# A change to a kernel

A Trainium2 kernel in Tile for eight cores. Each change is traced through the code before it is run; then its result is given, and at the end why.

## The inputs

From the reference program:

~~~python
D_MODEL = 1024
BATCH = 1
SEQ = 1024
DEPTH = 1
GRID_W = 64
NA_WIDTH = D_MODEL // 2
NA_HEADS = 8
NA_HEAD_DIM = NA_WIDTH // NA_HEADS
WIN_ROWS_MAX = 8
WIN_COLS = 16
POOL_WIDTH = D_MODEL - NA_WIDTH
POOL_WINDOWS = (2, 4, 8, 16)
POOL_GROUPS = len(POOL_WINDOWS)
POOL_GROUP_DIM = POOL_WIDTH // POOL_GROUPS
MIX_WIDTH = NA_WIDTH + POOL_WIDTH
IN_WIDTH = 3 * NA_WIDTH + POOL_WIDTH
D_FF = -(-8 * D_MODEL // (3 * 256)) * 256
EPS = 1e-6
kernel_name = "hybrid_neighbourhood_attn_multiscale_pool_block"
_drawn_inputs = setup_float32
def setup_float32(seed: int = 0) -> dict:
    key = jax.random.key(0)
    ks = jax.random.split(key, 14)
    f32 = jnp.float32
    nrm = lambda k, shape, fan_in: jax.random.normal(k, shape, f32) * fan_in ** -0.5
    gain = lambda k, shape: 1.0 + 0.02 * jax.random.normal(k, shape, f32)
    return {
        "x": jax.random.normal(ks[0], (BATCH, SEQ, D_MODEL), f32),
        "norm1_g": gain(ks[1], (DEPTH, D_MODEL)),
        "w_in": nrm(ks[2], (DEPTH, D_MODEL, IN_WIDTH), D_MODEL),
        "q_norm_g": gain(ks[3], (DEPTH, NA_HEAD_DIM)),
        "k_norm_g": gain(ks[4], (DEPTH, NA_HEAD_DIM)),
        "rpb": 0.1 * jax.random.normal(ks[5], (DEPTH, NA_HEADS, 2 * WIN_ROWS_MAX - 1, 2 * WIN_COLS - 1), f32),
        "w_pool": nrm(ks[6], (DEPTH, POOL_GROUPS, POOL_GROUP_DIM, POOL_GROUP_DIM), POOL_GROUP_DIM),
        "pool_scale": gain(ks[7], (DEPTH, POOL_WIDTH)),
        "w_out": nrm(ks[8], (DEPTH, MIX_WIDTH, D_MODEL), MIX_WIDTH),
        "norm2_g": gain(ks[9], (DEPTH, D_MODEL)),
        "w_gate": nrm(ks[10], (DEPTH, D_MODEL, D_FF), D_MODEL),
        "w_up": nrm(ks[11], (DEPTH, D_MODEL, D_FF), D_MODEL),
        "w_down": nrm(ks[12], (DEPTH, D_FF, D_MODEL), D_FF),
    }
def setup_float32(seed=0):
    import zlib
    import numpy as np
    out = dict(_drawn_inputs(seed))
    spreads = {}
    factors = {'norm1_g': 4.401,
     'q_norm_g': 8.0,
     'k_norm_g': 8.0,
     'rpb': 17.868,
     'pool_scale': 4.978,
     'norm2_g': 12.57}
    for name, (base, spread) in spreads.items():
        noise = np.random.default_rng([zlib.crc32(name.encode()), seed]).standard_normal(out[name].shape)
        drawn = base * np.exp(spread * noise) if base else spread * noise
        out[name] = __import__('jax').numpy.asarray(drawn.astype(out[name].dtype))
    for name, factor in factors.items():
        out[name] = (out[name] * factor).astype(out[name].dtype)
    return out
def setup_inputs():
    return {k: jnp.asarray(v).astype(jnp.bfloat16) for k, v in setup_float32(0).items()}
~~~

## The kernel

This version passes the check below. Lines that stand in the diff are not repeated here, as marked.

~~~python
import numpy as np
import ml_dtypes
from concourse import mybir
import concourse.bass as bass
from concourse.libnrt import PhysicalAddress, get_dma_mask_from_physical, logical_to_physical_core_id
BF = mybir.dt.bfloat16
F32 = mybir.dt.float32
ALU = mybir.AluOpType
ACTF = mybir.ActivationFunctionType
POOL_ENG = mybir.EngineType.Pool
# ... lines 11 to 16 stand in the diff
G4 = ("core_a", "core_b")
def input_shard_spec():
    return {
        "rpb": (None, G4, None, None),
        "w_pool": (None, G4, None, None),
        "pool_scale": (None, G4),
        "w_gate": (None, None, "hbm"),
        "w_up": (None, None, "hbm"),
        "w_down": (None, "hbm", None),
    }
def _slot_block(s, k):
    if s == 0:
        return (7, 0, 1, 2, 3, 4)[k]
    return (0, 7, 6, 5, 4, 3)[k]
def _tokens(b):
    r = np.arange(16)[:, None]
    i = np.arange(8)[None, :]
    return (r * 64 + 8 * b + i).reshape(-1)
def _tables():
    t = np.arange(1024)
    row_start = np.clip(np.arange(16) - 4, 0, 8)
    col_start = np.clip(np.arange(64) - 8, 0, 48)
    r, c = t // 64, t % 64
    rv = (r[None, :] >= row_start[r][:, None]) & (r[None, :] < row_start[r][:, None] + 8)
    cv = (c[None, :] >= col_start[c][:, None]) & (c[None, :] < col_start[c][:, None] + 16)
    mask = np.where(rv & cv, 0.0, BIG)
    out = np.zeros((8, 128, 1408), np.float32)
    for g, w in enumerate((2, 4, 8, 16)):
        lo, hi = np.clip(t - w // 2, 0, 1024), np.clip(t + w // 2, 0, 1024)
        band = ((t[:, None] >= lo[None, :]) & (t[:, None] < hi[None, :])) / (hi - lo)[None, :]
        band = band - np.eye(1024)
        for s in range(2):
            tok = [_tokens(_slot_block(s, k)) for k in range(6)]
            sub = lambda a, b: band[np.ix_(tok[a], tok[b])]
            mats = [sub(0, 1), sub(1, 1), sub(2, 1), sub(1, 2), sub(2, 2), sub(3, 2)]
            for j in (2, 3, 4):
                assert np.array_equal(sub(j - 1, j), mats[3])
                assert np.array_equal(sub(j, j), mats[4])
                assert np.array_equal(sub(j + 1, j), mats[5])
            msk = lambda a, b: mask[np.ix_(tok[b], tok[a])]
            inner = [msk(1, 2), msk(2, 2), msk(3, 2)]
            for j in (2, 3, 4):
                for d in range(3):
                    assert np.array_equal(msk(j - 1 + d, j), inner[d])
            edge = [msk(1, 1), msk(2, 1)]
            out[2 * g + s] = np.concatenate(mats + inner + edge, axis=1)
    return out.astype(ml_dtypes.bfloat16)
def kernel(tc, ins, outs):
    nc = tc.nc
    out = outs[0]
    x = ins["x"][0]
    tab_d = nc.inline_tensor(_tables(), name="tables")
    def partner_send(cc, dst, src, sem):
        for arm in tc.SwitchCoreId([POOL_ENG], n=128):
            pa = PhysicalAddress.from_phys(logical_to_physical_core_id(arm.logical ^ 1), node_id=arm.node_id_4)
            cc.remote_dma(dst, src, remote_sem=sem, pid=pa.pnc, routing_id=pa.rid, dma_engine_mask=0xFFFF)
    with (
        tc.sbuf_pool(name="const", bufs=1) as cp,
        tc.sbuf_pool(name="work", bufs=2) as wk,
        tc.psum_pool(name="big", bufs=3) as pbig,
        tc.psum_pool(name="tr", bufs=2) as ptr,
        tc.psum_pool(name="mid", bufs=1) as pmid,
        tc.psum_pool(name="xo", bufs=2) as pxo,
    ):
        pid = nc.sync.partition_id()
# ... lines 82 to 89 stand in the diff
                                base=0, pattern=[[-1, 128]], channel_multiplier=1)
        mhalf = cp.tile([128, 8], F32, name="mhalf")
        nc.vector.memset(mhalf[:], -0.5)
        gains = cp.tile([16, 128], BF, name="gains")
        nc.scalar.dma_start(out=gains[0:8, :], in_=ins["norm1_g"][0].rearrange("(c p) -> c p", p=128))
        nc.scalar.dma_start(out=gains[8:16, :], in_=ins["norm2_g"][0].rearrange("(c p) -> c p", p=128))
        gains3 = cp.tile([3, 128], BF, name="gains3")
        for n, name in enumerate(("q_norm_g", "k_norm_g")):
            nc.scalar.dma_start(out=gains3[n:n + 1, :].rearrange("o (t d) -> o t d", t=2),
                                in_=ins[name][0:1].unsqueeze(1).to_broadcast([1, 2, 64]))
        nc.scalar.dma_start(out=gains3[2:3, :], in_=ins["pool_scale"][0:1])
        wpool = cp.tile([128, 128], BF, name="wpool")
        zn = cp.tile([120, 2, 24], BF, name="zn")
        rpb = ins["rpb"][0]
        for h in range(2):
            win_ap = rpb[h]
            src = bass.AP(tensor=win_ap.tensor, offset=win_ap.offset, ap=[[1, 8], [31, 15], [1, 24]])
            nc.gpsimd.dma_start(out=zn[:, h, :], in_=src)
        nc.gpsimd.dma_start(out=wpool[:], in_=ins["w_pool"][0, 0])
        xv = x.rearrange("(r b i) d -> r b i d", r=16, b=8)
        wv = ins["w_in"][0].rearrange("(c p) (f g n) -> p f c g n", p=128, f=4, g=4)
        xs = cp.tile([128, 4, 1024], BF, name="xs")
        win = cp.tile([128, 4, 8, 128], BF, name="win")
        tab = cp.tile([128, 1408], BF, name="tab")
        xres = cp.tile([128, 1024], BF, name="xres")
        def load_x(j):
            blk = nc.s_assert_within((j - 1) + hlf * (9 - 2 * j), 0, 7)
# ... lines 117 to 131 stand in the diff
            if len(chain) >= DEPTH:
                tc.add_manual_dep(one, chain[-DEPTH].name, SYNC)
            chain.append(one)
        prefetch(xres[:], x[bass.ds(pid * 128, 128)])
        wout = cp.tile([128, 8, 1024], BF, name="wout")
        wo_d = ins["w_out"][0].rearrange("(c p) d -> p c d", p=128)
        for c in (4, 5, 6, 7, 0, 1, 2, 3):
            prefetch(wout[:, c], wo_d[:, c])
        wg = cp.tile([128, 8, 1408], BF, name="wg")
        wu = cp.tile([128, 8, 1408], BF, name="wu")
        wd = cp.tile([128, 11, 1024], BF, name="wd")
        wg_d = ins["w_gate"][0].rearrange("(c p) f -> p c f", p=128)
        wu_d = ins["w_up"][0].rearrange("(c p) f -> p c f", p=128)
        wd_d = ins["w_down"][0].rearrange("(c p) d -> p c d", p=128)
        for a, b in ((0, 512), (512, 1024), (1024, 1408)):
            for c in range(0, 8, 2):
                prefetch(wg[:, c:c + 2, a:b], wg_d[:, c:c + 2, a:b])
                prefetch(wu[:, c:c + 2, a:b], wu_d[:, c:c + 2, a:b])
        for c in range(11):
            prefetch(wd[:, c], wd_d[:, c])
        gath = [cp.tile([128, 8, w], BF, name=f"gath{n}") for n, w in enumerate(PIECES)]
        sel = cp.tile([120, 31, 8], BF, name="sel")
# ... lines 154 to 170 stand in the diff
        gqk = cp.tile([128, 4], F32, name="gqk")
        zs = cp.tile([120, 2, 24], BF, name="zs")
        bint = cp.tile([128, 2, 384], BF, name="bint")
        bedge = cp.tile([128, 2, 256], BF, name="bedge")
        sndp = cp.tile([128, 8, 64], BF, name="sndp")
        rcvp = cp.tile([128, 8, 64], BF, name="rcvp")
        snda = cp.tile([128, 8, 64], BF, name="snda")
# ... lines 178 to 194 stand in the diff
            nc.vector.tensor_scalar(msx[:, 0, sl], ssx[:, sl], EPS, None, op0=ALU.add)
            nc.vector.tensor_scalar(msx[:, 1, sl], ssx[:, sl], EPS, EPS, op0=ALU.add, op1=ALU.mult)
# ... lines 197 to 212 stand in the diff
        def norm_apply(ps, rs):
            nb = wk.tile([128, 256], BF, name="nb")
            nc.vector.tensor_tensor(heads(nb[:]), heads(ps[:]), pairs(rs[:]).unsqueeze(3).to_broadcast([128, 2, 2, 64]), op=ALU.mult)
            return nb
        def norm_turn(nb):
            tp = ptr.tile([128, 8, 128], BF, name="tr")
# ... lines 219 to 310 stand in the diff
                    nc.tensor.matmul(bv[:, :, kr, :], lhsT=sel[:, 15 - kr:31 - kr].rearrange("p a b -> p (a b)"),
# ... lines 312 to 334 stand in the diff
            nc.vector.tensor_tensor_reduce(sb[:, 0:nk], sp[:, 0:nk], bias, op0=ALU.add, op1=ALU.min,
                                           scale=1.0, scalar=3e38, accum_out=mn[:])
            pb = wk.tile([128, 384], BF, name="pb")
            nc.scalar.activation(pb[:, 0:nk], sb[:, 0:nk], ACTF.Exp, scale=-1.0, bias=mn[:])
            st[u] = (keys, pb)
        def turn(u):
            keys, pb = st[u]
            nk = len(keys)
            tp = ptr.tile([128, 8, 128], BF, name="tr")
# ... lines 344 to 477 stand in the diff
                gus[f] = pbig.tile([128, 2, 2, 128], F32, name="big")
            gu = gus[f]
# ... lines 480 to 496 stand in the diff
        pso = cp.tile([128, 1024], BF, name="pso")
        psr = cp.tile([128, 1024], BF, name="psr")
        for n in range(2):
            dp = pbig.tile([128, 512], F32, name="big")
            for f in range(11):
                nc.tensor.matmul(dp[:], lhsT=act[:, f, 1], rhs=wd[:, f, n * 512:(n + 1) * 512], start=(f == 0), stop=(f == 10))
            nc.scalar.copy(pso[:, n * 512:(n + 1) * 512], dp[:])
        with tc.collective(replica_groups=GROUPS, stream="c5", shared_outs=[psr[:]], sems=1) as cc:
# ... lines 505 to 521 stand in the diff
                    node = arm.node_id_4
                    mine = arm.logical % 8
                    home = logical_to_physical_core_id(arm.logical - mine)
                    me = logical_to_physical_core_id(arm.logical)
                    pa = PhysicalAddress.from_phys(home, node_id=node)
                    mask = get_dma_mask_from_physical(me, home)
                    if mine:
                        cc.remote_dma(every[:, mine], every[:, 0], remote_sem=sem, pid=pa.pnc, routing_id=pa.rid, dma_engine_mask=mask)
                    else:
                        cc.wait_entry_barrier(synchronizes=[])
                        total = sum(bin(get_dma_mask_from_physical(logical_to_physical_core_id(arm.logical + r), home)).count("1")
                                    for r in range(1, 8))
                        cc.wait_inc(sem, total, acquire=[every[:, 1:8]])
            nc.sync.dma_start(out=odst[:, :, cs], in_=every[:])
~~~

## The check

Each version is built for the chip and then run in the instruction-level simulator with its race detector on. The run must end, and the outputs must be finite and agree with the reference within bounds. A version can fail by a data race, a semaphore race, a deadlock, NaN or inf, wrong values, a read of memory that it has not written, or a refusal by the build. The simulator fills memory that was never written with NaN and refuses most reads of bytes that still belong to an earlier tile. Tile gives a tile its slot at its first write; tiles of one tag take their slots in the order in which the code first writes them, while other ready work may be reordered; a deadlock over slots is found when the kernel is built.

## Change 1, to the kernel above

~~~diff
--- before.py
+++ after.py
@@ -11,6 +11,7 @@
 GROUPS = [list(range(8))]
 EPS = 1e-6
 DEPTH = 2
+ON_DVE = (2, 6)
 PIECES = (256, 256, 256, 256)
 SYNC = mybir.DependencyInfo(mybir.DependencyClass.Sync, mybir.DependencyReason.DATA)
 BIG = 1e30
@@ -82,8 +83,10 @@
         grp = nc.s_assert_within(pid >> 1, 0, 3)
         hlf = pid & 1
         vpid = nc.vector.partition_id()
-        vh = nc.s_assert_within((vpid & 1) * 16, 0, 16)
-        vn = nc.s_assert_within(((vpid + 1) & 1) * 16, 0, 16)
+        one = vpid & 1
+        vh = nc.s_assert_within(one * 16, 0, 16)
+        vn = nc.s_assert_within(16 - one * 16, 0, 16)
+        jpos = {j: nc.s_assert_within((j - 1) + one * (5 - 2 * j), 0, 3) for j in (1, 2, 3, 4)}
         ident = cp.tile([128, 128], BF, name="ident")
         nc.gpsimd.memset(ident[:], 1.0)
         nc.gpsimd.affine_select(out=ident[:], in_=ident[:], compare_op=ALU.is_equal, fill=0.0,
@@ -117,15 +120,17 @@
             nc.sync.dma_start(out=xs[:, j - 1], in_=xv[:, bass.ds(blk, 1)])
         def load_w(f):
             nc.sync.dma_start(out=win[:, f], in_=wv[:, f, :, bass.ds(grp, 1), :])
+        tab_row = tab_d[bass.ds(pid, 1)]
+        load_x(1)
+        load_x(2)
+        load_w(1)
+        load_w(0)
+        load_x(3)
+        nc.sync.dma_start(out=tab[:, 768:1408], in_=tab_row[:, :, 768:1408])
+        load_w(2)
         load_x(4)
-        load_w(1)
-        load_x(1)
-        load_w(2)
         load_w(3)
-        load_x(2)
-        load_x(3)
-        load_w(0)
-        nc.sync.dma_start(out=tab[:], in_=tab_d[bass.ds(pid, 1)])
+        nc.sync.dma_start(out=tab[:, 0:768], in_=tab_row[:, :, 0:768])
         chain = []
         def prefetch(out_ap, in_ap):
             one = nc.sync.dma_start(out=out_ap, in_=in_ap).ins
@@ -154,17 +159,23 @@
         nc.gpsimd.memset(sel[:], -1.0)
         nc.gpsimd.affine_select(out=sel[:], in_=sel[:], compare_op=ALU.is_equal, fill=0.0, base=-127,
                                 pattern=[[1, 31], [15, 8]], channel_multiplier=1)
-        act1 = cp.tile([128, 4 * 128 + 130 + 4 * 128 + 3 * 130], BF, name="act1")
-        V = {4: act1[:, 512:642], **{j: act1[:, 1154 + 130 * (j - 1):1154 + 130 * j] for j in (1, 2, 3)}}
-        U = {j: act1[:, 642 + 128 * n:642 + 128 * (n + 1)] for n, j in enumerate((4, 1, 2, 3))}
-        for j in (1, 2, 3, 4):
-            nc.gpsimd.memset(V[j].rearrange("p (h d) -> p h d", h=2)[:, :, 64:65], 1.0)
-        exs = act1[:, 384:898]
-        exr = cp.tile([128, 514], BF, name="exr")
+        perm = cp.tile([128, 128], BF, name="perm")
+        permf = cp.tile([128, 128], F32, name="permf")
+        swap = lambda t: t.rearrange("p (r s c) -> p s r c", r=2, s=2)
+        nc.gpsimd.tensor_copy(swap(perm[:]), ident[:].rearrange("p (s r c) -> p s r c", r=2, s=2))
+        nc.gpsimd.tensor_copy(permf[:], perm[:])
+        ones = cp.tile([128, 64], BF, name="ones")
+        nc.gpsimd.memset(ones[:], 1.0)
+        onesf = cp.tile([128, 128], F32, name="onesf")
+        nc.gpsimd.memset(onesf[:], 1.0)
+        act1 = cp.tile([128, 12, 128], BF, name="act1")
+        kT = {j: act1[:, j - 1] for j in (1, 2, 3, 4)}
+        V = {4: act1[:, 4], 1: act1[:, 9], 2: act1[:, 10], 3: act1[:, 11]}
+        U = {4: act1[:, 5], 1: act1[:, 6], 2: act1[:, 7], 3: act1[:, 8]}
+        exs = act1[:, 3:7]
+        exr = cp.tile([128, 4, 128], BF, name="exr")
         qT = cp.tile([128, 4, 128], BF, name="qT")
         xT = cp.tile([128, 4, 8, 128], BF, name="xT")
-        order = (4, 1, 2, 3)
-        pos = {j: n for n, j in enumerate(order)}
         msx = cp.tile([128, 3, 4], F32, name="msx")
         ssx = cp.tile([128, 4], F32, name="ssx")
         gT = cp.tile([128, 16], F32, name="gT")
@@ -178,17 +189,17 @@
         rcva = cp.tile([128, 8, 64], BF, name="rcva")
         h2o = cp.tile([128, 8, 128], BF, name="h2o")
         h2r = cp.tile([128, 8, 128], BF, name="h2r")
-        x1 = cp.tile([128, 1024], F32, name="x1")
+        def half(pool, name):
+            return pool.tile([128, 256], F32, name=name)
         def x_stats(j):
             junk = wk.tile([128, 1024], BF, name="junk")
-            nc.scalar.activation(junk[:], xs[:, j - 1], ACTF.Square, scale=1.0 / 32, accum_out=ssx[:, pos[j]:pos[j] + 1])
+            nc.scalar.activation(junk[:], xs[:, j - 1], ACTF.Square, scale=1.0 / 32, accum_out=ssx[:, j - 1:j])
         def x_turn(j):
-            n = pos[j]
             tp = ptr.tile([128, 8, 128], BF, name="tr")
             for c in range(8):
                 nc.tensor.transpose(tp[:, c], xs[:, j - 1, c * 128:(c + 1) * 128], ident[:])
             for c in (0, 4):
-                nc.vector.tensor_tensor(xT[:, n, c:c + 4], tp[:, c:c + 4],
+                nc.vector.tensor_tensor(xT[:, j - 1, c:c + 4], tp[:, c:c + 4],
                                         gT[:, c:c + 4].unsqueeze(2).to_broadcast([128, 4, 128]), op=ALU.mult)
         def x_scale(n):
             sl = slice(n, n + 2)
@@ -197,16 +208,16 @@
             nc.gpsimd.tensor_tensor(msx[:, 2, sl], msx[:, 0, sl], mhalf[:, 0:2], op=ALU.pow)
         def proj(o, f, j):
             for c in range(8):
-                nc.tensor.matmul(o, lhsT=xT[:, pos[j], c], rhs=win[:, f, c], start=(c == 0), stop=(c == 7))
+                nc.tensor.matmul(o, lhsT=xT[:, j - 1, c], rhs=win[:, f, c], start=(c == 0), stop=(c == 7))
         heads = lambda t: t.rearrange("p (n h d) -> p n h d", n=2, h=2)
         pairs = lambda t: t.rearrange("p (n h) -> p n h", n=2)
-        def norm_stats(ps, sl):
+        def norm_stats(ps, n):
             jk = wk.tile([128, 256], BF, name="jk")
             nc.scalar.activation(jk[:], ps[:], ACTF.Square, scale=0.125)
             ss = wk.tile([128, 4], F32, name="ss")
             nc.vector.tensor_reduce(ss[:], jk[:].rearrange("p (a d) -> p a d", d=64), axis=mybir.AxisListType.X, op=ALU.add)
             rr = wk.tile([128, 4], F32, name="rr")
-            nc.vector.tensor_tensor(pairs(rr[:]), pairs(ss[:]), msx[:, 1, sl].unsqueeze(2).to_broadcast([128, 2, 2]), op=ALU.add)
+            nc.vector.tensor_tensor(pairs(rr[:]), pairs(ss[:]), msx[:, 1, n:n + 2].unsqueeze(2).to_broadcast([128, 2, 2]), op=ALU.add)
             rs = wk.tile([128, 4], F32, name="rs")
             nc.gpsimd.tensor_tensor(rs[:], rr[:], mhalf[:, 0:4], op=ALU.pow)
             return rs
@@ -219,92 +230,19 @@
             for n in range(2):
                 nc.tensor.transpose(tp[:, n], nb[:, n * 128:(n + 1) * 128], ident[:])
             return tp
-        def put_v(j, ps):
-            n = pos[j]
-            nc.scalar.activation(V[j].rearrange("p (h d) -> p h d", h=2)[:, :, 0:64], ps.rearrange("p (h d) -> p h d", h=2),
-                                 ACTF.Copy, scale=msx[:, 2, n:n + 1])
-        def put_u(j, ps):
-            n = pos[j]
-            nc.scalar.activation(U[j], ps, ACTF.Copy, scale=msx[:, 2, n:n + 1])
+        def values_of(dst, f, j0, j1):
+            ps = half(pxo, "xo")
+            for n, j in enumerate((j0, j1)):
+                proj(ps[:, 128 * n:128 * n + 128], f, j)
+            for n, j in enumerate((j0, j1)):
+                nc.scalar.activation(dst[j], ps[:, 128 * n:128 * n + 128], ACTF.Copy, scale=msx[:, 2, j - 1:j])
         def spin(n):
             junk = pmid.tile([128, 512], F32, name="mid")
             for _ in range(n):
                 nc.tensor.matmul(junk[:, 0:128], lhsT=ident[:], rhs=ident[:], start=True, stop=True)
-        manual = tc.manual_schedule(engines={mybir.EngineType.PE, mybir.EngineType.DVE, mybir.EngineType.Activation})
-        manual.__enter__()
-        gps = pmid.tile([128, 20], BF, name="mid")
-        nc.tensor.transpose(gps[:, 0:16], gains[:], ident[0:16, 0:16])
-        nc.vector.tensor_copy(gT[:], gps[:, 0:16])
-        x_stats(4)
-        x_turn(4)
-        spin(10)
-        x_stats(1)
-        x_turn(1)
-        x_scale(0)
-        kA = pbig.tile([128, 256], F32, name="big")
-        proj(kA[:, 0:128], 1, 4)
-        proj(kA[:, 128:256], 1, 1)
-        rsA = norm_stats(kA, slice(0, 2))
-        nc.vector.tensor_copy(zs[:, :, 8:16], zn[:, :, 8:16])
-        nc.vector.tensor_copy(zs[:, :, 0:8], zn[:, :, bass.ds(vh, 8)])
-        nc.vector.tensor_copy(zs[:, :, 16:24], zn[:, :, bass.ds(vn, 8)])
-        vu = pbig.tile([128, 2, 2, 128], F32, name="big")
-        proj(vu[:, 0, 0], 2, 4)
-        proj(vu[:, 0, 1], 2, 1)
-        put_v(4, vu[:, 0, 0])
-        put_v(1, vu[:, 0, 1])
-        nbA = norm_apply(kA, rsA)
-        proj(vu[:, 1, 0], 3, 4)
-        proj(vu[:, 1, 1], 3, 1)
-        tp = norm_turn(nbA)
-        put_u(4, vu[:, 1, 0])
-        put_u(1, vu[:, 1, 1])
-        nc.vector.tensor_copy(act1[:, 384:512], tp[:, 0])
-        nc.vector.tensor_copy(act1[:, 0:128], tp[:, 1])
-        with tc.collective(replica_groups=GROUPS, stream="c1", shared_outs=[exr[:]], sems=1) as cc:
-            (sem,) = cc.sems
-            partner_send(cc, exr[:], exs, sem)
-            cc.wait_inc(sem, 16, acquire=[exr[:]])
-        x_turn(2)
-        x_stats(2)
-        x_turn(3)
-        x_stats(3)
-        x_scale(2)
-        kB = pbig.tile([128, 256], F32, name="big")
-        proj(kB[:, 0:128], 1, 2)
-        proj(kB[:, 128:256], 1, 3)
-        rsB = norm_stats(kB, slice(2, 4))
-        qa = pbig.tile([128, 256], F32, name="big")
-        proj(qa[:, 0:128], 0, 1)
-        proj(qa[:, 128:256], 0, 2)
-        rqa = norm_stats(qa, slice(1, 3))
-        gps = pmid.tile([128, 4], BF, name="mid")
-        nc.tensor.transpose(gps[:, 0:3], gains3[:], ident[0:3, 0:3])
-        nc.vector.tensor_copy(gqk[:, 0:3], gps[:, 0:3])
-        nc.vector.scalar_tensor_tensor(gqk[:, 3:4], gqk[:, 0:1], -0.125, gqk[:, 1:2], op0=ALU.mult, op1=ALU.mult)
-        pscale = gqk[:, 2:3]
-        nbB = norm_apply(kB, rsB)
-        vu = pbig.tile([128, 2, 2, 128], F32, name="big")
-        proj(vu[:, 0, 0], 2, 2)
-        proj(vu[:, 0, 1], 2, 3)
-        put_v(2, vu[:, 0, 0])
-        put_v(3, vu[:, 0, 1])
-        tp = norm_turn(nbB)
-        nc.vector.tensor_copy(act1[:, 128:384], tp[:, 0:2].rearrange("p a b -> p (a b)"))
-        proj(vu[:, 1, 0], 3, 2)
-        proj(vu[:, 1, 1], 3, 3)
-        nqa = norm_apply(qa, rqa)
-        put_u(2, vu[:, 1, 0])
-        put_u(3, vu[:, 1, 1])
-        qb = pbig.tile([128, 256], F32, name="big")
-        proj(qb[:, 0:128], 0, 4)
-        proj(qb[:, 128:256], 0, 3)
-        rqb = norm_stats(qb, slice(0, 4, 3))
-        tp = norm_turn(nqa)
-        nc.vector.tensor_scalar(qT[:, 1:3], tp[:, 0:2], gqk[:, 3:4], None, op0=ALU.mult)
-        for h in range(2):
+        def biases(h):
             for dst, m0, o0, no in ((bedge, 1152, 1, 2), (bint, 768, 0, 3)):
-                bp = pxo.tile([128, 512], F32, name="xo")
+                bp = pbig.tile([128, 512], F32, name="big")
                 bv = bp[:, 0:128 * no].rearrange("p (o k i) -> p o k i", o=no, k=16)
                 nc.tensor.matmul(bp[:, 0:128 * no], lhsT=ident[:], rhs=tab[:, m0:m0 + 128 * no], start=True, stop=False)
                 for kr in range(16):
@@ -312,23 +250,23 @@
                                      rhs=zs[:, h, 8 * o0:8 * o0 + 8 * no].rearrange("p (o i) -> p o i", o=no),
                                      start=False, stop=(kr == 15))
                 nc.scalar.copy(dst[:, h], bp[:, 0:128 * no])
-        nqb = norm_apply(qb, rqb)
-        tp = norm_turn(nqb)
-        nc.vector.tensor_scalar(qT[:, 0:4:3], tp[:, 0:2], gqk[:, 3:4], None, op0=ALU.mult)
-        vsrc = {5: exr[:, 128:258], **V}
+        vsrc = {5: exr[:, 1], **V}
         units = [(j, h) for j in (1, 2, 3, 4) for h in range(2)]
         st = {}
         def scores(u):
             j, h = units[u]
             keys = [1, 2] if j == 1 else [j - 1, j, j + 1]
-            nk = len(keys) * 128
             hp = slice(64 * h, 64 * h + 64)
             sp = pbig.tile([128, 512], F32, name="big")
             own = [k for k in keys if k < 5]
-            nc.tensor.matmul(sp[:, 0:len(own) * 128], lhsT=qT[hp, pos[j]],
-                             rhs=act1[hp, 128 * (own[0] - 1):128 * own[-1]], start=True, stop=True)
+            nc.tensor.matmul(sp[:, 0:len(own) * 128], lhsT=qT[hp, j - 1], rhs=act1[hp, own[0] - 1:own[-1]], start=True, stop=True)
             if 5 in keys:
-                nc.tensor.matmul(sp[:, 256:384], lhsT=qT[hp, pos[j]], rhs=exr[hp, 0:128], start=True, stop=True)
+                nc.tensor.matmul(sp[:, 256:384], lhsT=qT[hp, j - 1], rhs=exr[hp, 0], start=True, stop=True)
+            st[u] = (keys, sp)
+        def softmax(u):
+            j, h = units[u]
+            keys, sp = st[u]
+            nk = len(keys) * 128
             sb = wk.tile([128, 384], F32, name="sb")
             mn = wk.tile([128, 1], F32, name="mn")
             bias = bedge[:, h] if j == 1 else bint[:, h]
@@ -344,134 +282,188 @@
             for n in range(nk):
                 nc.tensor.transpose(tp[:, n], pb[:, n * 128:(n + 1) * 128], ident[:])
             pt = wk.tile([128, 3, 128], BF, name="pt")
-            if u in (2, 6):
+            if u in ON_DVE:
                 nc.vector.tensor_copy(pt[:, 0:nk], tp[:, 0:nk])
             else:
                 nc.scalar.copy(pt[:, 0:nk], tp[:, 0:nk])
             st[u] = (keys, pt)
+        def place(t, j):
+            return t[:].rearrange("p s (r j i) -> p (s r) j i", r=2, j=4)[:, :, bass.ds(jpos[j], 1), :]
         def values(u):
             j, h = units[u]
             keys, pt = st[u]
+            hp = slice(64 * h, 64 * h + 64)
             if h == 0:
                 st[j, "o"] = pmid.tile([128, 512], F32, name="mid")
             ops = st[j, "o"]
-            for n, key in enumerate(keys):
-                nc.tensor.matmul(ops[:, 65 * h:65 * h + 65], lhsT=pt[:, n], rhs=vsrc[key][:, 65 * h:65 * h + 65],
-                                 start=(n == 0), stop=(n == len(keys) - 1))
+            for k, w in ((0, None), (1, ones)):
+                for n, key in enumerate(keys):
+                    nc.tensor.matmul(ops[hp, 128 * k:128 * k + 128], lhsT=(w[:] if k else vsrc[key][:, hp]), rhs=pt[:, n],
+                                     start=(n == 0), stop=(n == len(keys) - 1))
             if h:
-                ov = ops[:, 0:130].rearrange("p (h d) -> p h d", h=2)
-                rinv = wk.tile([128, 2], F32, name="rinv")
-                nc.vector.reciprocal(rinv[:].unsqueeze(2), ov[:, :, 64:65])
-                on = wk.tile([128, 128], BF, name="on")
-                nc.vector.tensor_tensor(on[:].rearrange("p (h d) -> p h d", h=2), ov[:, :, 0:64],
-                                        rinv[:].unsqueeze(2).to_broadcast([128, 2, 64]), op=ALU.mult)
-                st[j, "on"] = on
-        def place(t, j0, nj):
-            return t[:].rearrange("p s (r j i) -> p j (s r) i", r=2, j=4)[:, j0:j0 + nj]
-        def finish(j):
-            tp = ptr.tile([128, 8, 128], BF, name="tr")
-            nc.tensor.transpose(tp[:, 0], st[j, "on"][:], ident[:])
-            nc.vector.tensor_copy(place(snda, j - 1, 1), tp[:, 0:1].rearrange("p j (a i) -> p j a i", i=8))
+                iv = wk.tile([128, 128], F32, name="iv")
+                nc.vector.reciprocal(iv[:], ops[:, 128:256])
+                w4 = lambda t: t.rearrange("p (a b i) -> p a b i", b=1, i=8)
+                nc.vector.tensor_tensor(place(snda, j), w4(ops[:, 0:128]), w4(iv[:]), op=ALU.mult)
         def pool():
-            usrc = {0: exr[:, 386:514], 5: exr[:, 258:386], **U}
-            dps = pxo.tile([128, 512], F32, name="xo")
-            for j in (1, 2, 3, 4):
-                m = 0 if j == 1 else 3
-                for n, (src, mm) in enumerate(((j - 1, m), (j, m + 1), (j + 1, m + 2))):
-                    nc.tensor.matmul(dps[:, (j - 1) * 128:j * 128], lhsT=usrc[src], rhs=tab[:, mm * 128:(mm + 1) * 128],
-                                     start=(n == 0), stop=(n == 2))
+            usrc = {0: exr[:, 3], 5: exr[:, 2], **U}
             dT = cp.tile([128, 512], BF, name="dT")
-            nc.vector.tensor_copy(dT[:, 0:256], dps[:, 0:256])
-            nc.scalar.copy(dT[:, 256:512], dps[:, 256:512])
+            for n, js in enumerate(((1, 2), (3, 4))):
+                dps = half(pxo, "xo")
+                for i, j in enumerate(js):
+                    m = 0 if j == 1 else 3
+                    for k, (src, mm) in enumerate(((j - 1, m), (j, m + 1), (j + 1, m + 2))):
+                        nc.tensor.matmul(dps[:, i * 128:i * 128 + 128], lhsT=usrc[src], rhs=tab[:, mm * 128:(mm + 1) * 128],
+                                         start=(k == 0), stop=(k == 2))
+                (nc.scalar.copy if n else nc.vector.tensor_copy)(dT[:, 256 * n:256 * n + 256], dps[:])
             st["dT"] = dT
         def pool2():
-            yps = pxo.tile([128, 512], F32, name="xo")
-            nc.tensor.matmul(yps[:], lhsT=wpool[:], rhs=st["dT"][:], start=True, stop=True)
-            yv = yps[:].rearrange("p (j a i) -> p j a i", j=4, i=8)
-            nc.vector.tensor_scalar(place(sndp, 0, 2), yv[:, 0:2], pscale, None, op0=ALU.mult)
-            nc.scalar.activation(place(sndp, 2, 2), yv[:, 2:4], ACTF.Copy, scale=pscale)
+            for n in range(2):
+                yps = half(pxo, "xo")
+                nc.tensor.matmul(yps[:], lhsT=wpool[:], rhs=st["dT"][:, 256 * n:256 * n + 256], start=True, stop=True)
+                for i in range(2):
+                    nc.vector.tensor_scalar(place(sndp, 2 * n + i + 1),
+                                            yps[:, i * 128:i * 128 + 128].rearrange("p (a b i) -> p a b i", b=1, i=8),
+                                            gqk[:, 2:3], None, op0=ALU.mult)
             with tc.collective(replica_groups=GROUPS, stream="c2", shared_outs=[rcvp[:]], sems=1) as cc:
                 (sem,) = cc.sems
                 cc.remote_dma_broadcast_einops(rcvp[:], sndp[:], remote_sem=sem, rearrange="R p S f -> S p R f")
                 cc.wait_inc(sem, 16, acquire=[rcvp[:]])
-        def permute(eng, name, src):
-            dst = cp.tile([128, 4, 128], BF, name=name)
-            dv = dst[:].rearrange("p g (r s c) -> p g r s c", r=2, s=2)
-            sv = src[:].rearrange("p (g s) (r c) -> p g r s c", s=2, r=2)
-            eng.tensor_copy(dv[:, :, :, 0], sv[:, :, :, 0])
-            d1 = dv[:, :, :, 1].rearrange("p g r (j i) -> p g r j i", i=8)
-            s1 = sv[:, :, :, 1].rearrange("p g r (j i) -> p g r j i", i=8)
-            for j in range(4):
-                eng.tensor_copy(d1[:, :, :, j], s1[:, :, :, 3 - j])
-            return dst
         xo = []
         def out_start():
-            xo.extend(pxo.tile([128, 512], F32, name="xo") for _ in range(2))
-            for n in range(2):
-                nc.tensor.matmul(xo[n][:], lhsT=ident[:], rhs=xres[:, n * 512:(n + 1) * 512], start=True, stop=False)
-        def out_proj(l, c0, n, gs, last=False):
-            for g in gs:
-                nc.tensor.matmul(xo[n][:], lhsT=l[:, g], rhs=wout[:, c0 + g, n * 512:(n + 1) * 512], start=False,
-                                 stop=last and g == 3)
-        for t in range(11):
-            if t < 8:
-                scores(t)
-            if 0 <= t - 1 < 8:
-                turn(t - 1)
-            if t == 1:
-                pool()
-            if t == 2:
-                pool2()
-            if 0 <= t - 2 < 8:
-                values(t - 2)
-            if t == 5:
-                out_start()
-            if t == 7:
-                lp = permute(nc.gpsimd, "lp", rcvp)
-            if 0 <= t - 3 < 8 and units[t - 3][1]:
-                finish(units[t - 3][0])
-            if t in (8, 9):
-                out_proj(lp, 4, t - 8, range(4))
+            xo.extend(half(p, n) for p, n in ((pxo, "xo"), (pxo, "xo"), (pbig, "big"), (pbig, "big")))
+            for c in range(8):
+                nc.tensor.matmul(xo[c // 2][:, 128 * (c & 1):128 * (c & 1) + 128], lhsT=xres[:, c * 128:(c + 1) * 128], rhs=perm[:],
+                                 start=True, stop=False)
+        def out_proj(rcv, w0, c, last):
+            for g in range(4):
+                nc.tensor.matmul(xo[c // 2][:, 128 * (c & 1):128 * (c & 1) + 128], lhsT=wout[:, w0 + g, c * 128:(c + 1) * 128],
+                                 rhs=rcv[:, 2 * g:2 * g + 2, :], start=False, stop=last and g == 3)
+        manual = tc.manual_schedule(engines={mybir.EngineType.PE, mybir.EngineType.DVE, mybir.EngineType.Activation})
+        manual.__enter__()
+        gps = pmid.tile([128, 20], BF, name="mid")
+        nc.tensor.transpose(gps[:, 0:16], gains[:], ident[0:16, 0:16])
+        nc.vector.tensor_copy(gT[:], gps[:, 0:16])
+        spin(10)
+        x_stats(1)
+        x_turn(1)
+        x_stats(2)
+        x_turn(2)
+        x_scale(0)
+        nc.vector.tensor_copy(zs[:, :, 8:16], zn[:, :, 8:16])
+        nc.vector.tensor_copy(zs[:, :, 0:8], zn[:, :, bass.ds(vh, 8)])
+        nc.vector.tensor_copy(zs[:, :, 16:24], zn[:, :, bass.ds(vn, 8)])
+        gps = pmid.tile([128, 4], BF, name="mid")
+        nc.tensor.transpose(gps[:, 0:3], gains3[:], ident[0:3, 0:3])
+        spin(8)
+        kA = half(pbig, "big")
+        proj(kA[:, 0:128], 1, 1)
+        proj(kA[:, 128:256], 1, 2)
+        rkA = norm_stats(kA, 0)
+        nc.vector.tensor_copy(gqk[:, 0:3], gps[:, 0:3])
+        nc.vector.scalar_tensor_tensor(gqk[:, 3:4], gqk[:, 0:1], -0.125, gqk[:, 1:2], op0=ALU.mult, op1=ALU.mult)
+        qA = half(pbig, "big")
+        proj(qA[:, 0:128], 0, 1)
+        proj(qA[:, 128:256], 0, 2)
+        rqA = norm_stats(qA, 0)
+        x_stats(3)
+        x_turn(3)
+        nkA = norm_apply(kA, rkA)
+        values_of(V, 2, 1, 2)
+        tp = norm_turn(nkA)
+        nc.vector.tensor_copy(act1[:, 0:2], tp[:, 0:2])
+        biases(0)
+        nqA = norm_apply(qA, rqA)
+        tp = norm_turn(nqA)
+        nc.vector.tensor_scalar(qT[:, 0:2], tp[:, 0:2], gqk[:, 3:4], None, op0=ALU.mult)
+        biases(1)
+        x_stats(4)
+        x_turn(4)
+        x_scale(2)
+        scores(0)
+        kB = half(pmid, "mid")
+        proj(kB[:, 0:128], 1, 3)
+        proj(kB[:, 128:256], 1, 4)
+        softmax(0)
+        scores(1)
+        rkB = norm_stats(kB, 2)
+        softmax(1)
+        qB = half(pxo, "xo")
+        proj(qB[:, 0:128], 0, 3)
+        proj(qB[:, 128:256], 0, 4)
+        turn(0)
+        rqB = norm_stats(qB, 2)
+        values_of(V, 2, 3, 4)
+        nkB = norm_apply(kB, rkB)
+        turn(1)
+        tp = norm_turn(nkB)
+        nc.vector.tensor_copy(act1[:, 2:4], tp[:, 0:2])
+        scores(2)
+        softmax(2)
+        values_of(U, 3, 4, 1)
+        with tc.collective(replica_groups=GROUPS, stream="c1", shared_outs=[exr[:]], sems=1) as cc:
+            (sem,) = cc.sems
+            partner_send(cc, exr[:], exs, sem)
+            cc.wait_inc(sem, 16, acquire=[exr[:]])
+        scores(3)
+        values(0)
+        nqB = norm_apply(qB, rqB)
+        softmax(3)
+        values_of(U, 3, 2, 3)
+        values(1)
+        turn(2)
+        tp = norm_turn(nqB)
+        nc.vector.tensor_scalar(qT[:, 2:4], tp[:, 0:2], gqk[:, 3:4], None, op0=ALU.mult)
+        scores(4)
+        turn(3)
+        softmax(4)
+        values(2)
+        scores(5)
+        softmax(5)
+        values(3)
+        turn(4)
+        pool()
+        scores(6)
+        softmax(6)
+        turn(5)
+        values(4)
+        pool2()
+        scores(7)
+        softmax(7)
+        values(5)
+        turn(6)
+        out_start()
+        turn(7)
+        values(6)
+        values(7)
         with tc.collective(replica_groups=GROUPS, stream="c3", shared_outs=[rcva[:]], sems=1) as cc:
             (sem,) = cc.sems
             cc.remote_dma_broadcast_einops(rcva[:], snda[:], remote_sem=sem, rearrange="R p S f -> S p R f")
             cc.wait_inc(sem, 16, acquire=[rcva[:]])
-        spin(24)
-        la = permute(nc.vector, "la", rcva)
-        out_proj(la, 0, 0, range(4), True)
-        out_proj(la, 0, 1, range(4), True)
-        junk = wk.tile([128, 1024], BF, name="junk")
-        ss2 = cp.tile([128, 2], F32, name="ss2")
-        nc.scalar.activation(junk[:, 0:512], xo[0][:], ACTF.Square, scale=1.0 / 32, accum_out=ss2[:, 0:1])
-        nc.scalar.activation(junk[:, 512:1024], xo[1][:], ACTF.Square, scale=1.0 / 32, accum_out=ss2[:, 1:2])
-        ms2 = cp.tile([128, 1], F32, name="ms2")
-        nc.vector.tensor_scalar(ms2[:], ss2[:, 0:1], ss2[:, 1:2], EPS, op0=ALU.add, op1=ALU.add)
-        rs2 = cp.tile([128, 1], F32, name="rs2")
-        nc.gpsimd.tensor_tensor(rs2[:], ms2[:], mhalf[:, 0:1], op=ALU.pow)
-        h2 = cp.tile([128, 1024], BF, name="h2")
-        spin(20)
-        nc.vector.tensor_scalar(h2[:, 0:512], xo[0][:], rs2[:], None, op0=ALU.mult)
-        nc.scalar.activation(h2[:, 512:1024], xo[1][:], ACTF.Copy, scale=rs2[:])
-        for c0, c1 in ((0, 5), (5, 8)):
-            tp = ptr.tile([128, 8, 128], BF, name="tr")
-            for c in range(c0, c1):
-                nc.tensor.transpose(tp[:, c], h2[:, c * 128:(c + 1) * 128], ident[:])
-            if c0:
-                for c in range(c0, c1):
-                    nc.scalar.activation(h2o[:, c], tp[:, c], ACTF.Copy, scale=gT[:, 8 + c:9 + c])
-            else:
-                nc.vector.tensor_tensor(h2o[:, c0:c1], tp[:, c0:c1],
-                                        gT[:, 8 + c0:8 + c1].unsqueeze(2).to_broadcast([128, c1 - c0, 128]), op=ALU.mult)
-        warm = cp.tile([128, 1], F32, name="warm")
-        nc.scalar.activation(warm[:], rs2[:], ACTF.Silu)
-        for n in range(2):
-            nc.vector.tensor_copy(x1[:, n * 512:(n + 1) * 512], xo[n][:])
+        for c in range(8):
+            out_proj(rcvp, 4, c, False)
+        spin(10)
+        sq = cp.tile([128, 8, 128], BF, name="sq")
+        x1 = cp.tile([128, 8, 128], BF, name="x1")
+        for m in range(4):
+            for c in (2 * m, 2 * m + 1):
+                out_proj(rcva, 0, c, True)
+            xm = xo[m][:].rearrange("p (c t) -> p c t", c=2)
+            nc.vector.tensor_tensor(h2o[:, 2 * m:2 * m + 2], xm, gT[:, 8 + 2 * m:10 + 2 * m].unsqueeze(2).to_broadcast([128, 2, 128]),
+                                    op=ALU.mult)
+            nc.scalar.activation(sq[:, 2 * m:2 * m + 2], xm, ACTF.Square)
+            for c in (0, 1):
+                nc.scalar.copy(x1[:, 2 * m + c].rearrange("p (r s c) -> p s r c", r=2, s=2),
+                               xo[m][:, 128 * c:128 * c + 128].rearrange("p (s r c) -> p s r c", r=2, s=2))
         manual.__exit__(None, None, None)
         with tc.collective(replica_groups=GROUPS, stream="c4", shared_outs=[h2r[:]], sems=1) as cc:
             (sem,) = cc.sems
             partner_send(cc, h2r[:], h2o[:], sem)
             cc.wait_inc(sem, 16, acquire=[h2r[:]])
         act = cp.tile([128, 11, 2, 128], BF, name="act")
+        rs2 = cp.tile([128, 1], F32, name="rs2")
+        rs2r = cp.tile([128, 1], F32, name="rs2r")
+        row = cp.tile([128, 2, 128], F32, name="row")
         gus = {}
         def gate_up(f, t):
             if t == 0:
@@ -480,17 +472,47 @@
             fs = slice(f * 128, (f + 1) * 128)
             for a, w in enumerate((wg, wu)):
                 for c in range(8):
-                    nc.tensor.matmul(gu[:, a, t], lhsT=w[:, c, fs], rhs=(h2o, h2r)[t][:, c], start=(c == 0), stop=(c == 7))
-        gate_up(0, 0)
-        gate_up(1, 0)
-        for f in range(11):
-            if f > 1:
-                gate_up(f, 0)
-            gate_up(f, 1)
-            gu = gus[f]
-            sg = wk.tile([128, 256], BF, name="sg")
-            nc.scalar.activation(sg[:], gu[:, 0].rearrange("p a b -> p (a b)"), ACTF.Silu)
-            nc.vector.tensor_tensor(act[:, f].rearrange("p a b -> p (a b)"), gu[:, 1].rearrange("p a b -> p (a b)"), sg[:], op=ALU.mult)
+                    nc.tensor.matmul(gu[:, a, t], lhsT=w[:, c, fs],
+                                     rhs=(h2o, h2r)[t][:, c].rearrange("p (s r c) -> p r s c", s=2, r=2),
+                                     start=(c == 0), stop=(c == 7))
+        def spread(t, col):
+            diag = wk.tile([128, 128], F32, name="diag")
+            nc.vector.tensor_scalar(diag[:], permf[:], col, None, op0=ALU.mult)
+            ps = pmid.tile([128, 128], F32, name="mid")
+            nc.tensor.matmul(ps[:], lhsT=onesf[:], rhs=diag[:], start=True, stop=True)
+            nc.vector.tensor_copy(row[:, t], ps[:])
+        with tc.manual_schedule(engines={mybir.EngineType.PE}):
+            gate_up(0, 0)
+            ps = pmid.tile([128, 1], F32, name="mid")
+            for c in range(8):
+                nc.tensor.matmul(ps[:], lhsT=sq[:, c], rhs=ones[:, 0:1], start=(c == 0), stop=(c == 7))
+            ms2 = cp.tile([128, 1], F32, name="ms2")
+            nc.vector.tensor_scalar(ms2[:], ps[:], 1.0 / 1024, EPS, op0=ALU.mult, op1=ALU.add)
+            nc.gpsimd.tensor_tensor(rs2[:], ms2[:], mhalf[:, 0:1], op=ALU.pow)
+            with tc.collective(replica_groups=GROUPS, stream="c6", shared_outs=[rs2r[:]], sems=1) as cc:
+                (sem,) = cc.sems
+                partner_send(cc, rs2r[:], rs2[:], sem)
+                cc.wait_inc(sem, 16, acquire=[rs2r[:]])
+            gate_up(1, 0)
+            gate_up(0, 1)
+            spread(0, rs2[:])
+            gate_up(1, 1)
+            gate_up(2, 0)
+            spread(1, rs2r[:])
+            for f in range(11):
+                if f > 1:
+                    if f > 2:
+                        gate_up(f, 0)
+                    gate_up(f, 1)
+                gu = gus[f]
+                flat = lambda t: t.rearrange("p a b -> p (a b)")
+                gs = wk.tile([128, 256], F32, name="gs")
+                nc.vector.tensor_tensor(gs[:], flat(gu[:, 0]), flat(row[:]), op=ALU.mult)
+                sg = wk.tile([128, 256], BF, name="sg")
+                nc.scalar.activation(sg[:], gs[:], ACTF.Silu)
+                us = wk.tile([128, 256], F32, name="us")
+                nc.vector.tensor_tensor(us[:], flat(gu[:, 1]), flat(row[:]), op=ALU.mult)
+                nc.vector.tensor_tensor(flat(act[:, f]), us[:], sg[:], op=ALU.mult)
         for t in gath:
             w = t.shape[-1]
             nc.gpsimd.tensor_copy(t[:], act[:, 0:2].rearrange("p a b c -> p (a b c)")[:, 0:w].unsqueeze(1).to_broadcast([128, 8, w]))
@@ -505,17 +527,18 @@
             (sem,) = cc.sems
             partner_send(cc, psr[:], pso[:], sem)
             cc.wait_inc(sem, 16, acquire=[psr[:]])
-        nc.vector.tensor_tensor(x1[:], x1[:], psr[:], op=ALU.add)
         odst = out[0].rearrange("(r p) d -> p r d", p=128)
         col = 0
         for n, w in enumerate(PIECES):
             dp = pbig.tile([128, 512], F32, name="big")
             cs = slice(col, col + w)
             col += w
+            for k in range(w // 128):
+                nc.tensor.matmul(dp[:, 128 * k:128 * k + 128], lhsT=x1[:, cs.start // 128 + k], rhs=ident[:], start=True, stop=False)
             for f in range(11):
-                nc.tensor.matmul(dp[:, 0:w], lhsT=act[:, f, 0], rhs=wd[:, f, cs], start=(f == 0), stop=(f == 10))
+                nc.tensor.matmul(dp[:, 0:w], lhsT=act[:, f, 0], rhs=wd[:, f, cs], start=False, stop=(f == 10))
             every = gath[n]
-            nc.vector.tensor_tensor(every[:, 0], dp[:, 0:w], x1[:, cs], op=ALU.add)
+            nc.vector.tensor_tensor(every[:, 0], dp[:, 0:w], psr[:, cs], op=ALU.add)
             with tc.collective(replica_groups=GROUPS, stream=f"fin{n}", shared_outs=[every[:, 1:8]], sems=1) as cc:
                 (sem,) = cc.sems
                 for arm in tc.SwitchCoreId([POOL_ENG], n=128):
~~~

### Trace

1. Hunks in order.
 - 1: `ON_DVE`.
 - 2: Vector-side register values `one`, `vh`, `vn`, `jpos`.
 - 3: load order of `xs`, `win`, `tab`; `tab` in two column ranges.
 - 4: new `perm`, `permf`, `ones`, `onesf`; `act1` becomes [128,12,128], `exr` [128,4,128].
 - 5, 6: `x1` moves, `half` helper, index `j - 1` instead of `pos[j]`.
 - 7: the projection schedule is removed and later rebuilt; `values_of` uses tag "xo"; `biases` moves to tag "big".
 - 8: `scores` and `softmax` split.
 - 9: transposed attention values, `place` with a register index, `pool`, `pool2`, `out_start`, `out_proj`, a new ordered block, then c3 and c4.
 - 10: gate/up with late normalisation, collective c6.
 - 11: residual enters the last product through the PE.

2. Registers. Old `vn` was `((vpid + 1) & 1) * 16`; new is `16 - one * 16`. For one = 0 both give 16, for one = 1 both give 0. `jpos`: j=1 gives 0 or 3, j=2 gives 1 or 2, j=3 gives 2 or 1, j=4 gives 3 or 0. All lie within 0..3. The users of `place` are `nc.vector` only (`tensor_tensor` in `values`, `tensor_scalar` in `pool2`), which matches the engine whose partition id was read.

3. Loads. `tab[:, 768:1408]` and `tab[:, 0:768]` together cover all 1408 columns. `load_x` is called for 1, 2, 3, 4 and `load_w` for 0..3. Nothing is left unwritten.

4. `act1` layout. `kT` takes 0..3, V4 is 4, U4 is 5, U1..U3 are 6..8, V1..V3 are 9..11. `exs` is slots 3..6: k4, V4, U4, U1. On arrival `exr` 0 is the key, 1 the value, 2 U4, 3 U1. `vsrc[5] = exr[:, 1]` and `usrc = {0: exr[:, 3], 5: exr[:, 2]}` agree. `exs` needs `values_of(U, 3, 4, 1)`, `values_of(V, 2, 3, 4)` and `act1[:, 2:4]`, all written before c1. The `ones` columns of V are gone, and `values` uses `ones` as weights instead.

5. New ordered block, opened by `manual = tc.manual_schedule(engines={PE, DVE, Activation})`. PSUM slots: big 3, tr 2, mid 1, xo 2, which is 8 banks in all, so no tag has a spare. The "mid" tag has a single slot and is walked by hand.
 - First tile: `gps` [128,20], PE transpose, then `nc.vector.tensor_copy(gT[:], gps[:, 0:16])`.
 - Second: `spin(10)` junk. The copy to `gT` depends only on `gps`, so the slot frees and spin runs.
 - Third: `gps = pmid.tile([128, 4], BF, name="mid")` with `nc.tensor.transpose(gps[:, 0:3], gains3[:], ...)`.
 - Fourth: `spin(8)`, which does `junk = pmid.tile([128, 512], F32, name="mid")` and a matmul into it.
 
 Who reads the third tile? `nc.vector.tensor_copy(gqk[:, 0:3], gps[:, 0:3])`, and it stands after `rkA = norm_stats(kA, 0)`.

6. Can that copy run before spin(8)? Vector order in the block, from the `zs` copies on: three `zs` copies, then in `norm_stats` `tensor_reduce(ss[:], jk[:]...)` and `tensor_tensor(rr...)`, then the `gqk` copy. The reduce needs `jk`, written by `nc.scalar.activation(jk[:], ps[:], ACTF.Square, ...)`, whose input is `kA`. `kA` is written by `proj(kA[:, 0:128], 1, 1)` and `proj(kA[:, 128:256], 1, 2)`, on the PE. On the PE these come after the eight spin matmuls.
 
 The circle is: spin's first matmul waits for the one mid slot; the slot is held by `gps` until the `gqk` copy; the copy is behind the reduce on Vector; the reduce waits for the Square; the Square waits for `proj`; `proj` is behind spin on the PE.

7. Is there a way out? Does spin use another tag? Its tile name is "mid", from `pmid` with `bufs=1`. May Vector move the copy ahead of the reduce? The block names DVE among its engines, so Vector follows the written order, and likewise the PE may not move `proj` ahead of spin. The removed code had the copy with no spin between the transpose and the read: there `proj` and `norm_stats(qa, ...)` came before the `gps` transpose. So the circle is new, and it holds on every core. How the builder treats the block's order internally is not printed; its name and engine list are what this rests on.

8. Remaining mid tiles, briefly. `kB` is read by the Square and by `norm_apply(kB, rkB)` before `values(0)` takes the slot; between them the PE has only `turn`, `norm_turn`, `scores` and `values_of` work, none needing mid. `st[1, "o"]` ends in `values(1)`, and `values(2)` follows. No second circle here.

9. Work tags. `pb` has 2 slots: softmax 0 and 1, then turn 0 and 1 before softmax 2; softmax 3 before turn 2 makes two live; softmax 4 follows turn 3. `pt`: turn 2 and 3 follow values 1; values 2 and 3 precede turn 4. "xo": `qB` plus one, with `qB` read by `norm_apply` before the second U pair. These settle.

10. `out_start`. Is the residual kept? For c=0: matmul to `xo[0][:, 0:128]` with `start=True`. For c=1: matmul to `xo[0][:, 128:256]` with `start=True`, same bank, same quadrants. The Trainium skill's PSUM page says a first matmul clears the written-bits of the whole 2 KiB bank over the quadrants written, not only its own columns. So after c=1 the bits of columns 0..127 are clear. Then `out_proj(rcvp, 4, 0, False)` with `start=False` overwrites those columns on g=0 and adds for g=1..3. `xres` is lost for c = 0, 2, 4, 6. That is half the features of x1.

11. The same shape recurs at the end: `for k in range(w // 128)` with `start=True` for k=0 and k=1 in one `dp`, then `start=False` over 0:256. Columns 0..127 lose x1. By contrast `proj`, `pool` and `gate_up` finish one group before the next starts, so the cleared bits there do no harm.

12. Others. `values` output at partitions 64h..64h+63 uses matching column tiles; `reciprocal` writes SBUF and each `tensor_tensor` has one PSUM input. `rs2r` is received under c6 before `spread(1, rs2r[:])`. The pool of `sq` is `cp`, written by Activation before the sum matmuls. No other fault found.

13. Weighing. The slot circle in steps 5 to 7 sits early in the program and does not depend on data; a deadlock over slots shows when the kernel is built, before any value exists. The written-bits loss of steps 10 and 11 would be met only if the kernel ran. Forecast: deadlock, with wrong values second.

Verdict before the run: it deadlocks (chance of passing: 4 in 100).

### Result

The version deadlocked.

~~~text
concourse.bass_interp.DeadlockException: Deadlock detected!
Tile mid_284 (needed by I-285, InstMatmult from kernel.py::242) is waiting for a slot of tag 'mid' (without tag= or offset=, a tile's tag is its name) of pool 'mid' (bufs=1); all of that tag's slots are held by mid_282.
If the tiles on a line above must be live at the same time, raise bufs= for their tag or give some of them another tag.
Core 0, ins I-286, InstMatmult from kernel.py::242 deadlocked waiting for instruction I-285, InstMatmult from kernel.py::242 to start in instruction I-286
Core 0, ins I-287, InstMatmult from kernel.py::242 deadlocked waiting for instruction I-286, InstMatmult from kernel.py::242 to start in instruction I-287
Core 0, ins I-294, InstMatmult from kernel.py::211 deadlocked waiting for instruction I-292, InstMatmult from kernel.py::242 to start in instruction I-294
Core 0, ins I-295, InstMatmult from kernel.py::211 deadlocked waiting for instruction I-294, InstMatmult from kernel.py::211 to start in instruction I-295
Core 0, ins I-296, InstMatmult from kernel.py::211 deadlocked waiting for instruction I-295, InstMatmult from kernels/tile_own_3
~~~

## Trying a fix

Steps 5 to 7: `mid_284`, wanted by I-285 (line 242), is `spin(8)`'s `junk`; `mid_282` is the `gains3` `gps`; line 211 is `proj`; the message is cut. The read must precede the spin. Steps 10 and 11 hold too: only a bank's first matmul may start.

~~~diff
--- before.py
+++ after.py
@@ -335,5 +335,5 @@
             for c in range(8):
                 nc.tensor.matmul(xo[c // 2][:, 128 * (c & 1):128 * (c & 1) + 128], lhsT=xres[:, c * 128:(c + 1) * 128], rhs=perm[:],
-                                 start=True, stop=False)
+                                 start=(c % 2 == 0), stop=False)
         def out_proj(rcv, w0, c, last):
             for g in range(4):
@@ -356,4 +356,5 @@
         gps = pmid.tile([128, 4], BF, name="mid")
         nc.tensor.transpose(gps[:, 0:3], gains3[:], ident[0:3, 0:3])
+        nc.vector.tensor_copy(gqk[:, 0:3], gps[:, 0:3])
         spin(8)
         kA = half(pbig, "big")
@@ -361,5 +362,4 @@
         proj(kA[:, 128:256], 1, 2)
         rkA = norm_stats(kA, 0)
-        nc.vector.tensor_copy(gqk[:, 0:3], gps[:, 0:3])
         nc.vector.scalar_tensor_tensor(gqk[:, 3:4], gqk[:, 0:1], -0.125, gqk[:, 1:2], op0=ALU.mult, op1=ALU.mult)
         qA = half(pbig, "big")
@@ -535,5 +535,5 @@
             col += w
             for k in range(w // 128):
-                nc.tensor.matmul(dp[:, 128 * k:128 * k + 128], lhsT=x1[:, cs.start // 128 + k], rhs=ident[:], start=True, stop=False)
+                nc.tensor.matmul(dp[:, 128 * k:128 * k + 128], lhsT=x1[:, cs.start // 128 + k], rhs=ident[:], start=(k == 0), stop=False)
             for f in range(11):
                 nc.tensor.matmul(dp[:, 0:w], lhsT=act[:, f, 0], rhs=wd[:, f, cs], start=False, stop=(f == 10))
~~~

With the copy first, `gps` releases its slot without needing `kA`. In each residual bank the even block clears all bits, the odd block finds its bits clear and overwrites, and later products add to both. The `big`, `tr`, `xo` and `work` tags settle in the written order. The remaining risk is a fault in a collective or in the register-indexed `place` that the deadlock hid, or the bf16 rounding of `x1`. Chance of passing: 80 in 100.

The patched version stopped with an error in the simulator.

~~~text
concourse.bass_interp.WorkerFailure: Worker process crashed during simulation: 1 (exit code 1), 3 (exit code 1), 4 (exit code 1), 5 (exit code 1), 6 (exit code 1), 7 (exit code 1), 8 (exit code 1)
Worker 1 raised RuntimeError: I-993: start=False matmul into xo_905 outside an open accumulation group in that PSUM bank (none started, already stopped, or the data belongs to another group): missing start=True?
(The other workers' errors are in this exception's `raised`, and on stderr.)
~~~

### A second try, on top of the first

The first fault is gone: every core reached the simulator, and another fault now shows, brought in because the first patch joined two column blocks into one group and left its end alone. I-993 is a `start=False` matmul into `xo_905`. The first `out_start` tile carries `c` 0 and 1. The numbers printed earlier advance by one per tile or matmul; counted so, I-993 is likely `out_proj(rcva, 0, 1, True)` at `g` 0. Just before it, `out_proj(rcva, 0, 0, True)` sets `stop` at `g` 3, which ends the bank's only group, so the odd block adds outside an open one. The same holds in all four `xo` tiles. A repair has to stop only at the last matmul of the odd block. The final product already stops once, at `f` 10.

~~~diff
--- before.py
+++ after.py
@@ -339,5 +339,5 @@
             for g in range(4):
                 nc.tensor.matmul(xo[c // 2][:, 128 * (c & 1):128 * (c & 1) + 128], lhsT=wout[:, w0 + g, c * 128:(c + 1) * 128],
-                                 rhs=rcv[:, 2 * g:2 * g + 2, :], start=False, stop=last and g == 3)
+                                 rhs=rcv[:, 2 * g:2 * g + 2, :], start=False, stop=last and g == 3 and c % 2 == 1)
         manual = tc.manual_schedule(engines={mybir.EngineType.PE, mybir.EngineType.DVE, mybir.EngineType.Activation})
         manual.__enter__()
~~~

Each `xo` bank now has one start, at the even residual block, and one stop, at the end of the odd block, and both column blocks are read only after that. In the final product `k` 1 joins the group that `k` 0 opened. The likely way to fail is that the simulator keeps the odd block apart from the even one, or that a later collective or the tolerance on the outputs fails, since neither has been reached. Chance of passing: 80 in 100.

The patched version passed the check.

The run confirms the early copy, the single `start` and the single `stop` together; no hunk passed alone, and nothing ran on a chip. The patch cures the slot circle and the lost bits for the check and gives up no part of the change. The `stop` edit answers the simulator's group rule; the chip's bits ignore that flag.

Corrections: "only a bank's first matmul may start" is false, since `proj` starts a second group once the first is finished. "every core reached the simulator" is more than the message shows: it lists seven workers. The second try's count to I-993 runs across collectives whose instruction numbers are not printed. That the first patch brought the second fault in is not shown: the early `stop` stood in the change itself, and the unpatched program never reached that matmul.

## Why change 1 failed

Two things decide the deadlock: the one slot of `mid`, read in the code and in the message, and the written order that `tc.manual_schedule` keeps for its engines. Before the change the copy stood directly behind the transpose, with no `mid` tile between them.

Two rules govern the faults that the deadlock hid. By the Trainium skill's PSUM page, a first matmul clears the written-bits of the whole bank over its quadrants, so of two column blocks that both accumulate later only the one issued first may carry `start`. The simulator also keeps one open group for them: of these matmuls, one with `start=False` is refused once the bank's group has stopped. Hence one `stop`, on the last matmul of the odd block. By the same page `last_mm` has no observable effect on hardware, so the second rule belongs to the check. Before the change each `xo` tile of the output projection was one block with one start and one stop.

On a chip. The build stops while the instructions are being ordered, so no program exists and nothing reaches a chip.

The trace in hindsight. The forecast was right. Steps 5 to 7 decided it: the third `mid` tile is read only after work queued behind the fourth.

Step 8 is false where it says "the PE has only `turn`, `norm_turn`, `scores` and `values_of` work": `proj(qB[:, 0:128], 0, 3)` and `proj(qB[:, 128:256], 0, 4)` also stand between `kB` and `values(0)`. They use `xo`, so no `mid` slot is involved.

Step 7 inferred the block's ordering from its name. The printed message shows it for the PE only; for Vector it is the repair, which moves the copy ahead in the written order, that bears it out.

Steps 10 and 11 name a real loss of bits, but no run tested it alone: both tries already carried the cure for `start`. Step 12's "No other fault found" missed the `stop` of the even block, where the first try was refused. The patched version stops each residual bank once and passes.

To carry over. When a change to a manually ordered block puts a new tile of a one-slot tag between an earlier tile's write and its last read, check that the read is queued ahead of any work that depends on instructions behind the new tile. Where two column blocks of one PSUM bank, over the same quadrants, accumulate in turns, give them one start, on the first matmul, and one stop, on the last.
